# A change to a kernel

A Trainium2 kernel in raw Bass. Each change is traced through the code before it is run; then its result is given, and at the end why.

## The inputs

From the reference program:

~~~python
D_MODEL = 1024
BATCH = 1
SEQ = 256
DEPTH = 2
N_HEADS = 16
HEAD_DIM = D_MODEL // N_HEADS
ROPE_THETA = 10000.0
NORM_EPS = 1e-6
PLE_DIM = 256
N_MIXERS = 2
N_MOBA_LAYERS = (DEPTH + 1) // 2
N_NSA_LAYERS = DEPTH // 2
NEG_INF = -1e30
FORCE_SCORE = 1e30
MOBA_BLOCK = 256
MOBA_TOPK = 3
MOBA_Q_CHUNK = 16
MOBA_IN = 4 * D_MODEL
NSA_KV_GROUPS = 4
NSA_HEADS_PER_GROUP = N_HEADS // NSA_KV_GROUPS
NSA_KV_DIM = NSA_KV_GROUPS * HEAD_DIM
NSA_N_BRANCH = 3
CMP_LEN = 32
CMP_STRIDE = 16
CMP_HIDDEN = 4 * HEAD_DIM
SEL_BLOCK = 64
SEL_TOPN = 16
WINDOW = 512
NSA_Q_CHUNK = 64
NSA_IN = D_MODEL + 2 * NSA_N_BRANCH * NSA_KV_DIM + NSA_N_BRANCH * N_HEADS + D_MODEL
DEPTH_2 = 1
CHUNK = 64
MIX_WIDTH = D_MODEL
LRU_WIDTH = MIX_WIDTH // 2
LRU_BLOCKS = 8
LRU_BLOCK = LRU_WIDTH // LRU_BLOCKS
CONV_WIDTH = 4
LRU_C = 8.0
ATT_WIDTH = MIX_WIDTH - LRU_WIDTH
ATT_HEADS = 8
ATT_HEAD_DIM = ATT_WIDTH // ATT_HEADS
LEFT_CHUNKS = 8
BAND_CHUNKS = LEFT_CHUNKS + 1
REL_CLIP = 128
MEM_LEN = 256
def setup_inputs(seed=0):
    out = dict(first_inputs(seed))
    for name, value in second_inputs(seed + 1).items():
        if name != "x":
            out[name + "_2"] = value
    return out
def setup_inputs(seed=0):
    import zlib
    import numpy as np
    out = dict(_drawn_inputs(seed))
    spreads = {}
    factors = {'norm_gain': 6.655,
     'moba_q_gain': 8.0,
     'moba_k_gain': 8.0,
     'nsa_q_gain': 8.0,
     'nsa_k_gain': 8.0,
     'ple_gate_gain': 64.0,
     'gate_a_b_2': 64.0,
     'gate_x_b_2': 64.0,
     'norm_grp_a_2': 30.632,
     'norm_grp_b_2': 32.336,
     'norm_cross_2': 8.0,
     'norm_mem_2': 8.0,
     'norm_ffn_2': 28.376,
     'norm_final_2': 7.966,
     'norm_mix_2': 8.0,
     'conv_b_2': 8.0,
     'expert_u_2': 2.77}
    for name, (base, spread) in spreads.items():
        noise = np.random.default_rng([zlib.crc32(name.encode()), seed]).standard_normal(out[name].shape)
        drawn = base * np.exp(spread * noise) if base else spread * noise
        out[name] = __import__('jax').numpy.asarray(drawn.astype(out[name].dtype))
    for name, factor in factors.items():
        out[name] = (out[name] * factor).astype(out[name].dtype)
    return out
~~~

## The kernel

This version passes the check below. Parts that the changes do not touch are left out, as marked.

~~~python
import numpy as np
import concourse.bass as bass
from concourse import mybir
from contextlib import ExitStack
FP32 = mybir.dt.float32
F32R = mybir.dt.float32r
U32 = mybir.dt.uint32
ALU = mybir.AluOpType
ACT = mybir.ActivationFunctionType
AX = mybir.AxisListType
P = 128
T = 256
TT = T // P
D = 1024
KT = D // P
CW = 512
HEADS, HD = 16, 64
GROUPS = 4
EPS = 1e-6
# ... lines 20 to 22 left out
RING = 4
# ... lines 24 to 29 left out
MEM_HEADS, MEM_HD = 4, 256
# ... lines 31 to 34 left out
def first_of(name):
    return STREAM.index(name)
TAKER = ["V" if s in ("moba_out", "nsa_out", "mix_out", "mem_o") else "-" if s == "cmp" else "A" for s in STREAM]
def taken_before(c, who):
    return 2 * sum(1 for s in TAKER[:max(c, 0)] if s == who)
def columns(**widths):
    at, out = 0, {}
# ... lines 42 to 45 left out
KEEP, NKEEP = columns(ident=128, iota=128, iota16=16)
TAB, NTAB = columns(cos=2 * 64, sin=2 * 64, cmp_cos=64, cmp_sin=64, causal=256, zeros=256,
                    cmp_mask=2 * 4 * 128, chunk_mask=256, half=2)
NORMS = ["norm0", "ple_gain0", "norm1", "ple_gain1", "mix", "grp", "mem", "cross", "ffn"]
SML, NSML = columns(**{n: 8 for n in NORMS}, moba_q=64, moba_k=64, nsa_q=64, nsa_k1=64, nsa_k2=64, nsa_k0=64,
                    conv_w=16, conv_b=4, gate_a_b=4, gate_x_b=4, lam=4, pe=32, pT=2 * 2 * 256)
FRT, NFRT = columns(bias=8 * 256, wp=2 * 2048, w2=256, glw=8 * 48, bd=2 * 4 * 128)
def build(nc, x_d, mem_d, keep_d, tab_d, sml_d, frt_d, final_d, w_d, sk_d, ex_d, out_d):
    ctx = ExitStack()
    with ctx:
        def sb(name, shape, dt=FP32):
            return ctx.enter_context(nc.sbuf_tensor(name, shape, dt))
        def sem(name):
            return ctx.enter_context(nc.semaphore(name))
# ... lines 60 to 68 left out
        gact = sb("gact", [P, 2, T])
# ... lines 70 to 77 left out
        R = arena[:, base:base + 8192]
        rows = R.rearrange("p (t n) -> p t n", t=TT)
        QT = arena[:, base + 8192:base + 10240].rearrange("p (b t) -> p b t", t=T)
        KTb = arena[:, base + 10240:base + 12288].rearrange("p (b t) -> p b t", t=T)
        OR = arena[:, base + 12288:base + 14336].rearrange("p (t n) -> p t n", t=TT)
        S = arena[:, base + 14336:base + 16384]
        at_tab = base + 16384
        tab = arena[:, at_tab:at_tab + NTAB]
        sml = arena[:, at_tab + NTAB:at_tab + NTAB + NSML]
        frt = arena[:, at_tab + NTAB + NSML:at_tab + NTAB + NSML + NFRT]
# ... lines 88 to 93 left out
        def sm(name):
            return tb(name, SML, sml)
# ... lines 96 to 99 left out
        cosT = tb("cos").rearrange("p (t d) -> p t d", t=TT)
        sinT = tb("sin").rearrange("p (t d) -> p t d", t=TT)
        cmp_mask = tb("cmp_mask").rearrange("p (t g n) -> p t g n", t=TT, g=GROUPS)
        pT = sm("pT").rearrange("p (l k t) -> p l k t", l=2, k=2)
# ... lines 104 to 108 left out
        ss, var, root, rinv, tmp = (sc8[:, 16 * i:16 * i + 16] for i in range(5))
        mx = sc8[:, 80:84]
        sums = sc8[:, 84:96]
        rsum = sc8[:, 192:196]
        x_scale = sc8[:, 196:198]
        x_scale2 = sc8[:, 198:200]
        gl = sc8[:, 96:192].rearrange("p (t n) -> p t n", t=TT)
# ... lines 116 to 121 stand in the diff
        sk_loaded, final_loaded = sem("sk_loaded"), sem("final_loaded")
        hi_ready, lo_ready = sem("hi_ready"), sem("lo_ready")
        hThi_ready = sem("hThi_ready")
        hTlo_pool, hTlo_dve = sem("hTlo_pool"), sem("hTlo_dve")
        ftlo_pool, ftlo_dve = sem("ftlo_pool"), sem("ftlo_dve")
        uhi_ready, ulo_ready, vhi_ready, vlo_ready, ghi_ready, glo_ready = (
            sem(n) for n in ("uhi_ready", "ulo_ready", "vhi_ready", "vlo_ready", "ghi_ready", "glo_ready"))
        hotA, hotG, hotB, x_kept = sem("hotA"), sem("hotG"), sem("hotB"), sem("x_kept")
        ex_loaded = [sem(f"ex_loaded{i}") for i in range(XRING)]
        proj_done, takenA, takenV = sem("proj_done"), sem("takenA"), sem("takenV")
        rows_ready, tr_done, tr_taken = sem("rows_ready"), sem("tr_done"), sem("tr_taken")
        ss_ready, var_ready, root_ready = sem("ss_ready"), sem("var_ready"), sem("root_ready")
        scale_ready = sem("scale_ready")
        s_done, m_ready, p_ready, pt_done, pt_ready, o_done, o_taken = (
            sem(n) for n in ("s_done", "m_ready", "p_ready", "pt_done", "pt_ready", "o_done", "o_taken"))
        ple_done, ple_taken = sem("ple_done"), sem("ple_taken")
# ... lines 138 to 144 stand in the diff
        bias_ready = sem("bias_ready")
        sc_done, top_ready, g_exp = sem("sc_done"), sem("top_ready"), sem("g_exp")
        hot_ready, wt_done, wt_taken = sem("hot_ready"), sem("wt_done"), sem("wt_taken")
        a_done, a_gelu, g_ready, v_done = sem("a_done"), sem("a_gelu"), sem("g_ready"), sem("v_done")
        out_ready, out_stored = sem("out_ready"), sem("out_stored")
        vchain, achain = sem("vchain"), sem("achain")
        block = ctx.enter_context(nc.Block())
        odd_moba = [rows[:, b // 4, 256 * (b % 4):256 * (b % 4) + T] for b in range(8)]
        odd_nsa = [rows[:, b // 2, 1024 + 256 * (b % 2):1024 + 256 * (b % 2) + T] for b in range(4)]
        odd_nsa.append(rows[:, 0, 1536:1536 + T])
# ... lines 155 to 198 left out
        def groups_mem():
            for h0 in range(0, MEM_HEADS, 2):
                for t in range(TT):
                    jobs = [dict(q=[QT[:, 2 * h + k, P * t:P * t + P] for k in range(2)],
                                 k=[KTb[:, 2 * h + k, :] for k in range(2)], nk=T, mask=tb("zeros"),
                                 scale=MEM_HD ** -0.5,
# ... lines 205 to 208 left out
        for groups in (groups_moba, groups_nsa, groups_chunk, groups_mem):
            FIRST_JOB.append(n_jobs)
            PHASES.append([])
            for g in groups():
                for slot, j in enumerate(g["jobs"]):
# ... lines 214 to 216 left out
        def sum_of(j):
            at = 4 * (j["number"] % 3) + j["slot"]
            return sums[:, at:at + 1]
        def destinations(c):
# ... lines 221 to 226 stand in the diff
            if s == "mix_in":
                if i == 4:
                    return [vmix[:, t, :] for t in range(TT)]
                if i == 0:
# ... lines 231 to 235 left out
            if s in ("mem_k", "mem_q", "query"):
                dst = {"mem_k": KTb, "mem_q": QT, "query": QP}[s]
                return [dst[:, 4 * i + 2 * j:4 * i + 2 * j + 2, :] for j in range(2)]
# ... lines 239 to 244 stand in the diff
        xc = R[:, 1056:2080].rearrange("p (b t) -> p b t", b=4)
        gg = R[:, 2080:3104].rearrange("p (b t) -> p b t", b=4)
        ri = R[:, 3104:5152].rearrange("p (g b t) -> p g b t", g=2, b=4)
        la = R[:, 5152:6176].rearrange("p (b t) -> p b t", b=4)
        lb = R[:, 6176:7200].rearrange("p (b t) -> p b t", b=4)
        iota4 = tb("iota", KEEP, keep).unsqueeze(1).to_broadcast([P, 4, P])
# ... lines 251 to 255 left out
        V16 = tab[:, 0:512].rearrange("p (t b n) -> p t b n", t=TT, b=16)
        I16u = tab[:, 512:1024].bitcast(U32).rearrange("p (t b n) -> p t b n", t=TT, b=16)
        I16 = tab[:, 1024:1536].rearrange("p (t b n) -> p t b n", t=TT, b=16)
        TS = S[:, 768:896].rearrange("p (h n) -> p h n", h=PH)
        POS = S[:, 896:1024].bitcast(U32).rearrange("p (h n) -> p h n", h=PH)
# ... lines 261 to 270 left out
        twice = QT.rearrange("p b t -> p (b t)").rearrange("p (t n) -> p t n", t=TT)
        cmp_rows = KTb[:, 5, :]
        def tr_rows(src, out, gain):
            for t in range(TT):
                for h in range(2):
                    yield dict(blocks=[src[:, t, P * (4 * h + b):P * (4 * h + b) + P] for b in range(4)],
                               at=(slice(None), slice(4 * h, 4 * h + 4), slice(P * t, P * t + P)),
                               out=out[:, 4 * h:4 * h + 4, P * t:P * t + P],
                               gain=None if gain is None else sm(gain)[:, 4 * h:4 * h + 4], rows=t + 1)
# ... lines 280 to 329 left out
        def tr_base(name):
            i = NAMES.index(name)
            return sum(len(g) for _, g, _ in TR[:i]), sum(r for _, _, r in TR[:i])
        def tr_all(name):
            return tr_base(name)[0] + len(TR[NAMES.index(name)][1])
        final = arena[:, 0:D]
        @block.sync
        def _(sp_):
            sp_.dma_start(x, x_d).then_inc(x_loaded, 16)
            sp_.dma_start(keep[:, :], keep_d).then_inc(tab_loaded, 16)
            sp_.dma_start(sml, sml_d).then_inc(tab_loaded, 16)
            def load(u):
                if u >= RING:
                    sp_.wait_ge(lo_ready, u - RING + 1)
                sp_.dma_start(slots[u % RING], w_d[u]).then_inc(w_loaded[u % RING], 16)
# ... lines 345 to 352 stand in the diff
                    sp_.dma_start(OR, mem_d).then_inc(mem_loaded, 16)
                if u == 2 * first_of("query"):
                    sp_.wait_ge(o_done, FIRST_JOB[3] + len(PHASES[3]))
                    sp_.dma_start(subk.rearrange("p b n -> p (b n)"), sk_d).then_inc(sk_loaded, 16)
                load(u)
            sp_.wait_ge(wt_done, T // 4)
            for i in range(XRING):
                sp_.dma_start(xslots[i], ex_d[i]).then_inc(ex_loaded[i], 16)
            ex_rounds = ex_d[2:].rearrange("(g j) p n -> j g p n", j=XBODY)
            for i in range(XRING, 2 + XBODY):
                sp_.wait_ge(vlo_ready, i - XRING + 1)
                sp_.dma_start(xslots[i % XRING], ex_d[i]).then_inc(ex_loaded[i % XRING], 16)
            with sp_.Fori(1, (N_KEYS - 2) // XBODY) as g:
                for j in range(XBODY):
                    sp_.wait_ge(vlo_ready, g * XBODY + (2 + j - XRING + 1))
                    sp_.dma_start(xslots[(2 + j) % XRING], ex_rounds[j, bass.ds(g, 1)].rearrange("o p n -> (o p) n"))\
                       .then_inc(ex_loaded[(2 + j) % XRING], 16)
            sp_.wait_ge(a_done, N_KEYS)
            sp_.wait_ge(g_ready, N_KEYS)
            sp_.dma_start(final, final_d).then_inc(final_loaded, 16)
            sp_.wait_ge(out_ready, 1)
            sp_.dma_start(out_d, x).then_inc(out_stored, 16)
            sp_.wait_ge(out_stored, 16)
# ... lines 376 to 382 left out
        def _(pe):
            mm = nc.tensor.matmul
            def transposes(name):
                groups, signals = tr_base(name)
                for i, g in enumerate(TR[NAMES.index(name)][1]):
                    n = groups + i
                    pe.wait_ge(rows_ready, signals + g["rows"])
# ... lines 390 to 401 left out
            def project(c):
                if c >= 2:
                    if taken_before(c - 1, "A"):
                        pe.wait_ge(takenA, taken_before(c - 1, "A"))
                    if taken_before(c - 1, "V"):
                        pe.wait_ge(takenV, taken_before(c - 1, "V"))
                for half in range(2):
# ... lines 409 to 414 left out
                    for i, j in order:
# ... lines 416 to 422 left out
                        for k in range(KT):
                            first, final = i == 0 and k == 0, i == 2 and k == KT - 1
                            if c in ACROSS:
                                last = mm(bank[2 * (c % 2) + half][:, T * j:T * j + T], w[:, k, P * j:P * j + P],
                                          h[:, k, :], start=first, stop=final)
                            else:
                                last = mm(bank[2 * (c % 2) + j][:, UC * half:UC * half + UC],
# ... lines 430 to 434 left out
                    project(c)
            def activations(name):
                pe.wait_ge(hThi_ready, parts_all(name))
                stage[0] = name
            def ple(layer):
                if layer == 0:
                    pe.wait_ge(frt_loaded, 32)
                for half in range(2):
                    project(first_of(f"ple{layer}") + half)
                    for t in range(TT):
                        n = 4 * layer + 2 * half + t
                        if n >= 2:
                            pe.wait_ge(ple_taken, n - 1)
                        for k in range(2):
                            last = mm(bank[6 + t][:, :], pT[:, layer, k, P * t:P * t + P],
                                      wp[:, layer, k, CW * half:CW * half + CW], start=(k == 0), stop=(k == 1))
                        last.then_inc(ple_done, 1)
            def attention(phase):
                jobs, n0 = PHASES[phase], FIRST_JOB[phase]
                for i in range(len(jobs) + 3):
                    if i < len(jobs):
# ... lines 456 to 458 left out
                        for k in range(len(j["q"])):
                            last = mm(bank[6 + n % 2][:, 0:j["nk"]], j["q"][k], j["k"][k], start=(k == 0),
                                      stop=(k == len(j["q"]) - 1))
                        last.then_inc(s_done, 1)
                    if 0 <= i - 2 < len(jobs):
                        j, n = jobs[i - 2], n0 + i - 2
                        pe.wait_ge(p_ready, n + 1)
                        for b in range(j["nk"] // P):
                            last = nc.tensor.transpose(bank[4 + n % 2][:, P * b:P * b + P],
                                                       Psb[n % 3][:, P * b:P * b + P], ident)
                        last.then_inc(pt_done, 1)
                    if i >= 3:
# ... lines 471 to 476 left out
                        for b in range(nb):
                            last = mm(bank[2 + j["number"] % 2][:, dv * j["slot"]:dv * (j["slot"] + 1)], PTsb[n % 2][:, b, :], j["v"][b], start=(b == 0),
                                      stop=(b == nb - 1))
                        last.then_inc(o_done, 1)
            pe.wait_ge(tab_loaded, 32)
            transposes("norm0")
            activations("norm0")
            project_all("moba_in")
            transposes("moba_q")
            transposes("moba_k")
            pe.wait_ge(tr_taken, tr_all("moba_k"))
            pe.wait_ge(takenA, taken_before(first_of("moba_out"), "A"))
            attention(0)
            transposes("moba_o")
# ... lines 491 to 498 left out
            for t in range(TT):
                for k in range(KT):
                    last = mm(bank[6][:, 48 * t:48 * t + 48], hT[:, k, P * t:P * t + P], glw[:, k, :],
                              start=(k == 0), stop=(k == KT - 1))
            last.then_inc(gl_done, 1)
            c = first_of("nsa_in")
# ... lines 505 to 519 stand in the diff
                for half in range(2):
                    u = 2 * (first_of("cmp") + v) + half
                    pe.wait_ge(hi_ready, u + 1)
                    pe.wait_ge(lo_ready, u + 1)
                    wh, wl = (w[:, half, :].rearrange("p (a n) -> p a n", a=8) for w in (whi, wlo))
                    for i, (f, w) in enumerate(((FThi, wh), (FThi, wl), (FTlo, wh))):
                        if i == 2:
                            pe.wait_ge((ftlo_pool, ftlo_dve)[half], v + 1)
                        for a in range(8):
                            last = mm(bank[6 + v][:, 0:256], f[:, 8 * half + a, :], w[:, a, :],
                                      start=(half == 0 and a == 0 and i == 0), stop=(half == 1 and a == 7 and i == 2))
                    last.then_inc(proj_done, 1)
                transposes(("nsa_q", "nsa_k")[v])
# ... lines 533 to 544 left out
            pe.wait_ge(cmp_ready, 1)
# ... lines 546 to 568 left out
            pe.wait_ge(takenA, taken_before(first_of("mix_out"), "A"))
# ... lines 570 to 581 left out
            pe.wait_ge(takenA, taken_before(first_of("mem_o"), "A"))
# ... lines 583 to 589 left out
            for q in range(5):
                if q < 4:
                    project(first_of("query") + q)
                if q > 0:
                    pe.wait_ge(takenA, taken_before(first_of("query") + q, "A"))
# ... lines 595 to 624 left out
            def out_tile(j, final):
                for t in range(TT):
                    for h in range(2):
                        at = slice(D + CW * h, D + CW * h + CW)
# ... lines 629 to 647 left out
        def _(pool):
            G = nc.gpsimd
            before = {2 * first_of(chunk) + (2 if first_of(chunk) else 1): stage for stage, chunk in SPLIT.items()}
            for u in range(2 * NCHUNK):
                if u in before:
                    n0 = parts_before(before[u])
                    for i, g in enumerate(TR[NAMES.index(before[u])][1][:2]):
                        pool.wait_ge(hThi_ready, n0 + i + 1)
                        G.tensor_tensor(hTlo[g["at"]], hT[g["at"]], hThi[g["at"]], ALU.subtract).then_inc(hTlo_pool, 1)
# ... lines 657 to 661 left out
                G.tensor_tensor(wlo[:, u % 2, :], slots[u % RING], whi[:, u % 2, :], ALU.subtract).then_inc(lo_ready, 1)
# ... lines 663 to 675 left out
        def _(act):
            A = nc.scalar.activation
            count = [0, 0, 0]
            def step(ins):
                count[0] += 1
                ins.then_inc(achain, 1)
                act.wait_ge(achain, count[0])
            def roots(n):
                count[1] += 1
                act.wait_ge(var_ready, count[1])
                A(root[:, 0:n], var[:, 0:n], ACT.Sqrt).then_inc(root_ready, 1)
# ... lines 687 to 694 left out
            def split():
# ... lines 696 to 699 left out
                act.wait_ge(w_loaded[u % RING], 16 * (u // RING + 1))
                if u >= 2:
                    act.wait_ge(proj_done, u - 1)
                A(whi[:, u % 2, :], slots[u % RING], ACT.Copy).then_inc(hi_ready, 1)
# ... lines 704 to 706 left out
            def take(c, func=ACT.Copy, scale=1.0):
                if c not in ACROSS:
                    split_on(c)
                for j, dst in enumerate(destinations(c)):
                    if c in ACROSS:
# ... lines 712 to 717 stand in the diff
                        A(dst, src, func, scale=half_of[:, 0:1])
                        A(QT[:, 4 + 2 * j:6 + 2 * j, :], src, func, scale=half_of[:, 1:2]).then_inc(takenA, 1)
                    else:
                        A(dst, src, func, scale=scale if isinstance(scale, float) else scale[:, j:j + 1]).then_inc(takenA, 1)
            def take_all(name, func=ACT.Copy, scale=1.0):
                for c in range(first_of(name), first_of(name) + STREAM.count(name)):
                    take(c, func, scale)
            def attention(phase):
                jobs, n0 = PHASES[phase], FIRST_JOB[phase]
                for i in range(len(jobs) + 2):
                    if i < len(jobs):
# ... lines 729 to 732 left out
                        A(Psb[n % 3][:, 0:j["nk"]], Msb[n % 2][:, 0:j["nk"]], ACT.Exp, bias=mx[:, n % 4:n % 4 + 1],
                          scale=-1.0, accum_out=sum_of(j)).then_inc(p_ready, 1)
                    if i >= 2:
# ... lines 736 to 739 left out
                        A(PTsb[n % 2][:, 0:j["nk"] // P, :],
                          bank[4 + n % 2][:, 0:j["nk"]].rearrange("p (b q) -> p b q", q=P), ACT.Copy).then_inc(pt_ready, 1)
            act.wait_ge(x_loaded, 16)
            squares(x, D, scratch=OR[:, 0])
            split()
            split()
            roots(2)
# ... lines 747 to 754 stand in the diff
            attention(0)
            for c in range(2):
                split_on(first_of("moba_out") + c)
            act.wait_ge(takenV, taken_before(first_of("ple0"), "V"))
            squares(x, D, scratch=OR[:, 0])
            roots(2)
# ... lines 761 to 764 left out
            roots(2)
            act.wait_ge(scale_ready, 3)
            act.wait_ge(gl_done, 1)
            for t in range(TT):
                last = A(gl[:, t, :], bank[6][:, 48 * t:48 * t + 48], ACT.Exp, scale=x_scale2[:, t:t + 1])
# ... lines 770 to 777 stand in the diff
                A(hid[v], bank[6 + v][:, 0:256], ACT.Gelu_apprx_tanh).then_inc(hid_gelu, 1)
            for v in range(2):
                act.wait_ge(hidT_done, v + 1)
                A(hidT[v], bank[6 + v][:, 256:512], ACT.Copy).then_inc(hidT_ready, 1)
            roots(1)
            act.wait_ge(takenA, taken_before(first_of("cmp"), "A"))
            act.wait_ge(tr_done, tr_all("nsa_k"))
            A(rows[:, :, 0:1024], rows[:, :, 2560:3584], ACT.Tanh, scale=0.5).then_inc(z_ready, 1)
# ... lines 786 to 788 left out
            act.wait_ge(takenV, taken_before(first_of("ple1"), "V"))
            squares(x, D, scratch=OR[:, 0])
            roots(2)
# ... lines 792 to 795 left out
            act.wait_ge(lam_v, 1)
            A(sp[:, 1, :], sp[:, 0, :], ACT.Exp, scale=-1.0).then_inc(lam_a, 1)
            act.wait_ge(lam_v, 2)
            A(sp[:, 3, :], sp[:, 2, :], ACT.Ln).then_inc(lam_a, 1)
            roots(2)
            c = first_of("mix_in")
            act.wait_ge(frt_loaded, 32)
            take(c)
            take(c + 1, ACT.Gelu_apprx_tanh)
            act.wait_ge(lam_v, 3)
            for g in range(2):
                act.wait_ge(ri_done, g + 1)
                for b in range(4):
                    last = A(ri[:, g, b, :], bank[6 + b // 2][:, T * (b % 2):T * (b % 2) + T], ACT.Exp, scale=-1.0,
# ... lines 810 to 826 left out
            act.wait_ge(takenV, taken_before(first_of("mem_k"), "V"))
# ... lines 828 to 835 left out
            act.wait_ge(takenV, taken_before(first_of("query"), "V"))
# ... lines 837 to 853 left out
            def gate_row(r, gate):
                A(onehot[:, r, 0, 3, :], onehot[:, r, 0, 3, :], ACT.Copy, scale=gate).then_inc(hotG, 1)
            def w_out(r, to):
                A(to, bank[6 + r % 2][:, :].rearrange("p (t n) -> p t n", t=4), ACT.Copy).then_inc(wt_taken, 1)
# ... lines 858 to 874 left out
            def gelu(i):
                A(gact[:, i % 2, :], bank[4 + i % 2][:, 0:T], ACT.Gelu_apprx_tanh).then_inc(a_gelu, 1)
            def hi_v(i):
                A(whi[:, i % 2, D:2 * D], xslots[i % XRING][:, D:2 * D], ACT.Copy).then_inc(vhi_ready, 1)
            def hi_g(i):
                A(ghi[:, i % 2, :], gact[:, i % 2, :], ACT.Copy).then_inc(ghi_ready, 1)
# ... lines 881 to 903 left out
        def _(dve):
            V = nc.vector
            count = [0, 0]
            def step(ins):
                count[0] += 1
                ins.then_inc(vchain, 1)
                dve.wait_ge(vchain, count[0])
            def rsqrt(n, inv):
                count[1] += 1
                V.tensor_scalar(var[:, 0:n], ss[:, 0:n], inv, EPS, ALU.mult, ALU.add).then_inc(var_ready, 1)
# ... lines 914 to 920 left out
            def row_norm(src, dst, width, parts, signal=rows_ready):
# ... lines 922 to 924 left out
                for t in range(TT):
                    for q in range(parts):
                        at = slice(width * q, width * q + width)
# ... lines 928 to 936 left out
            def take_transposed(name):
                n0 = tr_base(name)[0]
                for i, g in enumerate(TR[NAMES.index(name)][1]):
# ... lines 940 to 942 left out
                    src = bank[4 + n % 2][:, 0:P * nb].rearrange("p (b q) -> p b q", b=nb)
                    if "odd" in g:
                        V.tensor_scalar(g["out"], src, half_of[:, 0:1], None, ALU.mult)
                        if len(g["odd"].shape) == 4:
                            src = src.rearrange("p (a b) q -> p a b q", a=2)
                        V.tensor_scalar(g["odd"], src, half_of[:, 1:2], None, ALU.mult).then_inc(tr_taken, 1)
                    elif g["gain"] is None:
                        V.tensor_copy(g["out"], src).then_inc(tr_taken, 1)
# ... lines 951 to 953 left out
                    if name in SPLIT:
                        dve.wait_ge(tr_taken, n + 1)
                        V.tensor_copy(hThi[g["at"]], hT[g["at"]]).then_inc(hThi_ready, 1)
                dve.wait_ge(tr_taken, tr_all(name))
                if name in SPLIT:
                    dve.wait_ge(hThi_ready, parts_all(name))
                    for g in TR[NAMES.index(name)][1][2:]:
                        V.tensor_tensor(hTlo[g["at"]], hT[g["at"]], hThi[g["at"]], ALU.subtract).then_inc(hTlo_dve, 1)
            def head_norm_rope(seg, n, gain, cos, sin, last_signal=None):
                k = n * HD
                step(V.tensor_tensor(S[:, 0:k].rearrange("p (h d) -> p h d", h=n), seg, seg, ALU.mult))
                step(V.tensor_reduce(ss[:, 0:n], S[:, 0:k].rearrange("p (h d) -> p h d", h=n), AX.X, ALU.add))
                V.tensor_tensor(cosg, cos, gain, ALU.mult)
                V.tensor_tensor(sing[:, 0:32], sin[:, 0:32], gain[:, 32:64], ALU.mult)
                step(V.tensor_tensor(sing[:, 32:64], sin[:, 32:64], gain[:, 0:32], ALU.mult))
                rsqrt(n, 1.0 / HD)
                step(V.tensor_tensor(seg, seg, rinv[:, 0:n].unsqueeze(2).to_broadcast([P, n, HD]), ALU.mult))
                a = S[:, 0:k].rearrange("p (h d) -> p h d", h=n)
                b = S[:, 1024:1024 + k].rearrange("p (h d) -> p h d", h=n)
                V.tensor_tensor(a, seg, cosg.unsqueeze(1).to_broadcast([P, n, HD]), ALU.mult)
                V.tensor_tensor(b[:, :, 0:32], seg[:, :, 32:64], sing[:, 0:32].unsqueeze(1).to_broadcast([P, n, 32]), ALU.mult)
                step(V.tensor_tensor(b[:, :, 32:64], seg[:, :, 0:32], sing[:, 32:64].unsqueeze(1).to_broadcast([P, n, 32]), ALU.mult))
                last = V.tensor_tensor(seg, a, b, ALU.add)
                if last_signal is None:
# ... lines 978 to 983 stand in the diff
                    if not (0 <= i < len(jobs) and jobs[i]["ends"]):
                        return None
                    j = jobs[i]
                    k, dv, at = len(j["group"]["jobs"]), j["v"][0].shape[-1], 4 * (j["number"] % 3)
                    return (j, j["group"]["gates"], rsum[:, 0:k], sums[:, at:at + k],
                            bank[2 + j["number"] % 2][:, 0:k * dv].rearrange("p (j d) -> p j d", j=k),
                            gact[:, 0, 0:min(k * dv, T)].rearrange("p (j d) -> p j d", j=k))
# ... lines 991 to 993 left out
                for i in range(len(jobs) + 4):
# ... lines 995 to 1008 left out
                    if i < len(jobs):
# ... lines 1010 to 1014 left out
                        V.tensor_tensor_reduce(out=Msb[n % 2][:, 0:j["nk"]], in0=bank[6 + n % 2][:, 0:j["nk"]],
                                               in1=j["mask"], scale=-j["scale"], scalar=1e29 * j["scale"],
                                               op0=ALU.add, op1=ALU.min, accum_out=mx[:, c:c + 1]).then_inc(m_ready, 1)
# ... lines 1018 to 1022 left out
                    if second:
                        j, gates, factor, total, o, weighted = second
                        dve.wait_ge(o_done, n0 + i - 2)
                        V.tensor_tensor(j["group"]["out"] if gates is None else weighted, o,
                                        factor.unsqueeze(2).to_broadcast(list(o.shape)), ALU.mult).then_inc(o_taken, 1)
# ... lines 1028 to 1033 left out
            def silu_gate(layer, zcol, at):
# ... lines 1035 to 1037 left out
                for t in range(TT):
                    step(V.scalar_tensor_tensor(th[:, t], th[:, t], 1.0, z[:, t], ALU.add, ALU.mult))
                    V.scalar_tensor_tensor(OR[:, t, :], OR[:, t, :], 0.5, th[:, t], ALU.mult, ALU.mult).then_inc(rows_ready, 1)
            def add_to_x(name):
                for i in range(2):
                    c = first_of(name) + i
                    for t in range(TT):
                        dve.wait_ge(proj_done, 2 * c + 2)
                        at = slice(CW * i, CW * i + CW)
                        V.tensor_tensor(x[:, t, at], x[:, t, at], bank[2 * (c % 2) + t][:, :], ALU.add).then_inc(takenV, 1)
                dve.wait_ge(takenV, taken_before(first_of(name) + 2, "V"))
            def ple(layer):
                c0 = first_of(f"ple{layer}")
                for half in range(2):
                    for t in range(TT):
                        dve.wait_ge(ple_done, 4 * layer + 2 * half + t + 1)
                        dve.wait_ge(takenA, taken_before(c0 + half, "A") + t + 1)
                        g = rows[:, t, CW * half:CW * half + CW]
                        at = slice(CW * half, CW * half + CW)
                        step(V.scalar_tensor_tensor(g, g, 1.0, bank[6 + t][:, :], ALU.add, ALU.mult))
                        V.scalar_tensor_tensor(x[:, t, at], g, 0.5, x[:, t, at], ALU.mult, ALU.add).then_inc(ple_taken, 1)
                dve.wait_ge(ple_taken, 4 * layer + 4)
            dve.wait_ge(x_loaded, 16)
            dve.wait_ge(tab_loaded, 32)
# ... lines 1062 to 1074 stand in the diff
            silu_gate(0, 3072, 1024)
            take_transposed("moba_o")
            add_to_x("moba_out")
            dve.sem_inc(rows_ready, 2)
# ... lines 1079 to 1081 left out
            dve.sem_inc(rows_ready, 2)
            take_transposed("norm1")
            row_scale(-1.0)
            dve.wait_ge(gl_exp, 1)
            step(V.tensor_scalar(gl[:, :, :], gl[:, :, :], 1.0, None, ALU.add))
# ... lines 1087 to 1125 stand in the diff
                dve.wait_ge(proj_done, 2 * (first_of("cmp") + v))
                V.tensor_copy(FThi, FT[v]).then_inc(ft_ready, 1)
                dve.wait_ge(ft_ready, v + 1)
                V.tensor_tensor(FTlo[:, 8:16], FT[v][:, 8:16], FThi[:, 8:16], ALU.subtract).then_inc(ftlo_dve, 1)
# ... lines 1130 to 1132 left out
                take_transposed(("nsa_q", "nsa_k")[v])
            for v in range(2):
                dve.wait_ge(cmp_done, v + 1)
                step(V.tensor_copy(cmp_rows[:, HD * v:HD * v + HD], bank[6 + v][:, 0:HD]))
            head_norm_rope(cmp_rows[:, 0:HD].unsqueeze(1), 1, sm("nsa_k0"), tb("cmp_cos"), tb("cmp_sin"))
            step(V.tensor_copy(cmp_rows[:, 128:256].rearrange("p (b d) -> p b d", b=2),
                               cmp_rows[:, 0:HD].unsqueeze(1).to_broadcast([P, 2, HD])))
            dve.sem_inc(cmp_ready, 1)
            dve.sem_inc(rows_ready, 1)
# ... lines 1142 to 1146 left out
            dve.sem_inc(rows_ready, 2)
# ... lines 1148 to 1150 left out
            lam = sm("lam")
# ... lines 1152 to 1154 left out
            V.tensor_scalar(sp[:, 2, :], sp[:, 1, :], 1.0, None, ALU.add).then_inc(lam_v, 1)
            dve.wait_ge(lam_v, 2)
            step(V.tensor_scalar(sp[:, 0, :], sp[:, 2, :], -1.0, None, ALU.add))
            step(V.tensor_tensor(sp[:, 0, :], sp[:, 1, :], sp[:, 0, :], ALU.subtract))
            step(V.reciprocal(tmp[:, 0:4], sp[:, 2, :]))
            step(V.tensor_tensor(sp[:, 0, :], sp[:, 0, :], tmp[:, 0:4], ALU.mult))
            dve.wait_ge(lam_a, 2)
            step(V.tensor_tensor(sp[:, 0, :], sp[:, 0, :], sp[:, 3, :], ALU.add))
            step(V.tensor_scalar(tmp[:, 0:4], lam, -1.0, 0.0, ALU.mult, ALU.max))
            step(V.tensor_tensor(sp[:, 0, :], sp[:, 0, :], tmp[:, 0:4], ALU.add))
            step(V.tensor_scalar(sp[:, 1, :], sp[:, 0, :], 4.0, None, ALU.mult))
            V.tensor_scalar(sp[:, 4, :], sm("gate_a_b"), -1.0, None, ALU.mult)
            V.tensor_scalar(sp[:, 5, :], sm("gate_x_b"), -1.0, None, ALU.mult).then_inc(lam_v, 1)
            row_norm(x, OR, D, 1)
            last = V.scalar_tensor_tensor(bias, bias, 1.0 / SCALE, tb("chunk_mask").unsqueeze(1).to_broadcast([P, 8, 256]),
                                          ALU.mult, ALU.add)
            last.then_inc(bias_ready, 1)
            dve.wait_ge(bias_ready, 1)
            take_transposed("mix")
            step(V.memset(xpad[:, :, 0:3], 0.0))
            c = first_of("mix_in")
            dve.wait_ge(takenA, taken_before(c + 1, "A"))
            cw = sm("conv_w").rearrange("p (b j) -> p b j", b=4)
            for b in range(4):
                last = V.tensor_scalar(xc[:, b, :], xpad[:, b, 3:259], cw[:, b, 3:4], sm("conv_b")[:, b:b + 1], ALU.mult, ALU.add)
            step(last)
            for j in range(3):
                for b in range(4):
                    last = V.scalar_tensor_tensor(xc[:, b, :], xpad[:, b, j:j + T], cw[:, b, j:j + 1], xc[:, b, :],
                                                  ALU.mult, ALU.add)
# ... lines 1185 to 1205 left out
            dve.wait_ge(takenA, taken_before(c + 2, "A"))
            V.tensor_tensor(la, lb, gg, ALU.mult).then_inc(rows_ready, 1)
            take_transposed("y")
            attention(2)
            dve.sem_inc(y_ready, 1)
# ... lines 1211 to 1218 left out
            dve.sem_inc(rows_ready, 2)
# ... lines 1220 to 1245 left out
            for t in range(TT):
# ... lines 1247 to 1252 left out
                V.tensor_tensor(E, TS, TS[:, :, 0:1].to_broadcast([P, PH, 16]), ALU.subtract).then_inc(top_ready, 1)
# ... lines 1254 to 1269 left out
                V.tensor_tensor(SEL[:, 2, :].rearrange("p (h n) -> p h n", h=PH), E,
                                rinv[:, 0:8].unsqueeze(2).to_broadcast([P, PH, 16]), ALU.mult).then_inc(rows_ready, 1)
# ... lines 1272 to 1288 left out
            def finish_tile(i, ge, weights):
                ge(a_gelu, i + 1)
                V.tensor_tensor(gact[:, i % 2, :], gact[:, i % 2, :], weights, ALU.mult).then_inc(g_ready, 1)
# ... lines 1292 to 1295 left out
                V.tensor_tensor(glo[:, i % 2, :], gact[:, i % 2, :], ghi[:, i % 2, :], ALU.subtract).then_inc(glo_ready, 1)
# ... lines 1297 to 1319 left out
def constant_tables():
    tab, kept = np.zeros((P, NTAB), np.float32), np.zeros((P, NKEEP), np.float32)
    def put(name, a):
        to, at = (kept, KEEP[name]) if name in KEEP else (tab, TAB[name])
# ... lines 1324 to 1353 left out
def kernel(**inputs):
# ... lines 1355 to 1359 left out
    def chunk(w):
# ... lines 1361 to 1382 left out
    for name, g in dict(moba_q=f["moba_q_gain"][0], moba_k=f["moba_k_gain"][0], nsa_q=f["nsa_q_gain"][0],
                        nsa_k1=f["nsa_k_gain"][0, 1], nsa_k2=f["nsa_k_gain"][0, 2],
# ... lines 1385 to 1392 left out
    frt = np.zeros((P, NFRT), np.float32)
# ... lines 1394 to 1401 left out
    for g, name in enumerate(("gate_a_w_2", "gate_x_w_2")):
        for b in range(8):
            lo = 64 * (b % 2)
# ... lines 1405 to 1408 left out
    tab, kept = constant_tables()
# ... lines 1410 to 1419 left out
~~~

## The check

Each version is built for the chip and then run in the instruction-level simulator with its race detector on. The run must end, and the outputs must be finite and agree with the reference within bounds. A version can fail by a data race, a semaphore race, a deadlock, NaN or inf, wrong values, a read of memory that it has not written, or a refusal by the build. The simulator fills memory that was never written with NaN and refuses most reads of bytes that still belong to an earlier tile.

## Change 1, to the kernel above

~~~diff
--- before.py
+++ after.py
@@ -116,6 +116,8 @@
         sp = gact[:, 1, 128:152].rearrange("p (a b) -> p a b", b=4)
         cosg = gact[:, 0, 0:64]
         sing = gact[:, 0, 64:128]
+        turn_tab = [gact[:, i, :].rearrange("p (t d) -> p t d", t=TT) for i in range(2)]
+        sq = [S[:, 1024 * i:1024 * i + 1024].rearrange("p (t n) -> p t n", t=TT) for i in range(2)]
         bank = [ctx.enter_context(nc.psum_tensor(f"bank{i}", [P, 512], FP32)) for i in range(8)]
         w_loaded = [sem(f"w_loaded{i}") for i in range(RING)]
         x_loaded, tab_loaded, frt_loaded, mem_loaded = sem("x_loaded"), sem("tab_loaded"), sem("frt_loaded"), sem("mem_loaded")
@@ -138,7 +140,8 @@
         z_ready, gl_done, gl_exp = sem("z_ready"), sem("gl_done"), sem("gl_exp")
         ft_ready, hid_gelu, hidT_done, hidT_ready, cmp_done = (
             sem(n) for n in ("ft_ready", "hid_gelu", "hidT_done", "hidT_ready", "cmp_done"))
-        kv_rows_ready, cmp_ready = sem("kv_rows_ready"), sem("cmp_ready")
+        cmp_ready = sem("cmp_ready")
+        sq_ready, roped = sem("sq_ready"), sem("roped")
         dup_done, dup_taken = sem("dup_done"), sem("dup_taken")
         lam_a, lam_v, xc_ready, ri_done, ri_exp, u_ready, t_ready, y_ready = (
             sem(n) for n in ("lam_a", "lam_v", "xc_ready", "ri_done", "ri_exp", "u_ready", "t_ready", "y_ready"))
@@ -221,6 +224,8 @@
             s, i = STREAM[c], c - first_of(STREAM[c])
             if s in ("moba_in", "nsa_in"):
                 at = [0, 512, 1024, 1536, 2048, 2560, 3072, 3584][i]
+                if s == "nsa_in" and i == 0:
+                    return [twice[:, t, :].rearrange("p (g b d) -> p g b d", b=2, d=HD) for t in range(TT)]
                 if s == "nsa_in" and i < 3:
                     at = [1024, 0, 512][i]
                 return [rows[:, t, at:at + CW] for t in range(TT)]
@@ -239,6 +244,10 @@
             if s in ("ple0", "ple1"):
                 return [rows[:, t, CW * i:CW * i + CW] for t in range(TT)]
             raise ValueError(s)
+        ROPED = [first_of("moba_in") + i for i in range(4)] + [first_of("nsa_in") + i for i in range(1, 5)]
+        ROPE_COLS = [512] * 6 + [256] * 2
+        ROPE_GAIN = ["moba_q"] * 2 + ["moba_k"] * 2 + ["nsa_q"] * 2 + ["nsa_k1", "nsa_k2"]
+        ROPE_SMALL = [bank[6]] * 4 + [bank[7]] * 4
         ACROSS = {c for c in range(NCHUNK) if STREAM[c] in ("mem_k", "mem_q", "query")
                   or (STREAM[c] == "mix_in" and c - first_of("mix_in") < 4)}
         xpad = R[:, 0:4 * 260].rearrange("p (b t) -> p b t", b=4)
@@ -345,8 +354,9 @@
             for u in range(RING):
                 load(u)
             sp_.dma_start(tab, tab_d).then_inc(frt_loaded, 16)
-            sp_.dma_start(frt, frt_d).then_inc(frt_loaded, 16)
             for u in range(RING, 2 * NCHUNK):
+                if u == RING + 4:
+                    sp_.dma_start(frt, frt_d).then_inc(frt_loaded, 16)
                 if u == 2 * first_of("mem_k"):
                     sp_.wait_ge(tr_done, tr_all("grp"))
                     sp_.wait_ge(y_ready, 1)
@@ -505,15 +515,15 @@
             for i in range(7):
                 project(c + i)
                 if 1 <= i < 5:
-                    pe.wait_ge(kv_rows_ready, 2)
+                    pe.wait_ge(takenA, taken_before(c + 1, "A"))
                     pe.wait_ge(gl_exp, 1)
+                    if i > 1:
+                        pe.wait_ge(dup_taken, 4 * (i - 1))
                     for n in (2 * i - 2, 2 * i - 1):
-                        if n >= 2:
-                            pe.wait_ge(dup_taken, 2 * (n - 1))
                         for t in range(TT):
-                            last = nc.tensor.transpose(bank[6 + n % 2][:, P * t:P * t + P],
+                            last = nc.tensor.transpose(bank[6][:, T * (n % 2) + P * t:T * (n % 2) + P * t + P],
                                                        twice[:, t, P * n:P * n + P], ident)
-                        last.then_inc(dup_done, 1)
+                    last.then_inc(dup_done, 1)
             pe.wait_ge(dup_taken, 2 * 2 * GROUPS)
             for v in range(2):
                 pe.wait_ge(ft_ready, v + 1)
@@ -712,6 +722,14 @@
                         split()
                     act.wait_ge(proj_done, 2 * c + (j + 1 if c in ACROSS else 2))
                     src = bank[2 * (c % 2) + j][:, :]
+                    if c in ROPED:
+                        n = ROPED.index(c)
+                        if n >= 2 and j == 0:
+                            act.wait_ge(roped, n - 1)
+                        A(sq[n % 2][:, j, 0:ROPE_COLS[n]], src[:, 0:ROPE_COLS[n]], ACT.Square,
+                          scale=scale[:, j:j + 1]).then_inc(sq_ready, 1)
+                    if c == first_of("nsa_in"):
+                        src = src.rearrange("p (g d) -> p g d", d=HD).unsqueeze(2).to_broadcast([P, 8, 2, HD])
                     if c in ACROSS:
                         src = src.rearrange("p (b t) -> p b t", b=2)
                     if c == first_of("mix_in") + 3:
@@ -747,8 +765,6 @@
             act.wait_ge(scale_ready, 1)
             for c in range(8):
                 take(c, scale=x_scale)
-                if 2 <= c < 6:
-                    roots(HEADS)
             act.wait_ge(takenA, taken_before(first_of("moba_out"), "A"))
             act.wait_ge(tr_done, tr_all("moba_k"))
             A(rows[:, :, 1024:2048], rows[:, :, 3072:4096], ACT.Tanh, scale=0.5).then_inc(z_ready, 1)
@@ -770,8 +786,6 @@
             last.then_inc(gl_exp, 1)
             for i in range(7):
                 take(first_of("nsa_in") + i, scale=x_scale)
-                for n in {2: [HEADS], 3: [HEADS], 4: [GROUPS, GROUPS], 5: [GROUPS, GROUPS]}.get(i, []):
-                    roots(n)
             for v in range(2):
                 split_on(first_of("cmp") + v)
                 act.wait_ge(proj_done, 2 * (first_of("cmp") + v + 1))
@@ -978,6 +992,49 @@
                     step(last)
                 else:
                     last.then_inc(last_signal, 1)
+            def turn_tables(n):
+                g, to = ROPE_SMALL[n][:, 64:128], turn_tab[n // 2 % 2 if n < 6 else n % 2]
+                step(V.tensor_copy(g, sm(ROPE_GAIN[n])))
+                V.tensor_tensor(to[:, :, 0:64], cosT, g.unsqueeze(1).to_broadcast([P, TT, 64]), ALU.mult)
+                V.tensor_tensor(to[:, :, 64:96], sinT[:, :, 0:32], g[:, 32:64].unsqueeze(1).to_broadcast([P, TT, 32]), ALU.mult)
+                step(V.tensor_tensor(to[:, :, 96:128], sinT[:, :, 32:64], g[:, 0:32].unsqueeze(1).to_broadcast([P, TT, 32]),
+                                     ALU.mult))
+            def rope_chunk(n, at):
+                c, heads = ROPED[n], ROPE_COLS[n] // HD
+                k, y = TT * heads, ROPE_SMALL[n][:, 0:TT * heads]
+                to = turn_tab[n // 2 % 2 if n < 6 else n % 2]
+                seg = rows[:, :, at:at + HD * heads].rearrange("p t (h d) -> p t h d", d=HD)
+                a = sq[n % 2][:, :, 0:HD * heads].rearrange("p t (h d) -> p t h d", d=HD)
+                turned = [bank[4 + t][:, 0:HD * heads].rearrange("p (h d) -> p h d", d=HD) for t in range(TT)]
+                dve.wait_ge(sq_ready, TT * (n + 1))
+                step(V.tensor_reduce(ss[:, 0:k].rearrange("p (t h) -> p t h", t=TT), a, AX.X, ALU.add))
+                step(V.tensor_scalar(var[:, 0:k], ss[:, 0:k], 1.0 / HD, EPS, ALU.mult, ALU.add))
+                step(V.tensor_scalar(root[:, 0:k].bitcast(U32), var[:, 0:k].bitcast(U32), 1, None, ALU.logical_shift_right))
+                V.tensor_scalar(y.bitcast(U32), root[:, 0:k].bitcast(U32), -1.0, float(0x5f3759df), ALU.mult, ALU.add)
+                step(V.tensor_scalar(var[:, 0:k], var[:, 0:k], -0.5, None, ALU.mult))
+                for i in range(3):
+                    step(V.tensor_tensor(tmp[:, 0:k], var[:, 0:k], y, ALU.mult))
+                    step(V.tensor_tensor(tmp[:, 0:k], tmp[:, 0:k], y, ALU.mult))
+                    step(V.scalar_tensor_tensor(y, tmp[:, 0:k], 1.5, y, ALU.add, ALU.mult))
+                dve.wait_ge(takenA, taken_before(c + 1, "A"))
+                for t in range(TT):
+                    last = V.tensor_tensor(turned[t], seg[:, t], y[:, heads * t:heads * t + heads].unsqueeze(2)
+                                           .to_broadcast([P, heads, HD]), ALU.mult)
+                step(last)
+                for t in range(TT):
+                    last = V.tensor_tensor(a[:, t], turned[t], to[:, t, 0:64].unsqueeze(1).to_broadcast([P, heads, HD]), ALU.mult)
+                step(last)
+                for t in range(TT):
+                    for lo, at_ in ((0, 96), (32, 64)):
+                        last = V.tensor_tensor(turned[t][:, :, lo:lo + 32], turned[t][:, :, lo:lo + 32],
+                                               to[:, t, at_:at_ + 32].unsqueeze(1).to_broadcast([P, heads, 32]), ALU.mult)
+                step(last)
+                for t in range(TT):
+                    for lo in (0, 32):
+                        last = V.tensor_tensor(seg[:, t, :, lo:lo + 32], a[:, t, :, lo:lo + 32],
+                                               turned[t][:, :, 32 - lo:64 - lo], ALU.add)
+                last.then_inc(roped, 1)
+                dve.wait_ge(roped, n + 1)
             def attention(phase):
                 jobs, n0 = PHASES[phase], FIRST_JOB[phase]
                 def ended(i):
@@ -1062,13 +1119,13 @@
             dve.sem_inc(rows_ready, 2)
             take_transposed("norm0")
             row_scale(1.0)
-            dve.wait_ge(frt_loaded, 32)
-            for s, gain in enumerate(("moba_q", "moba_k")):
-                for t in range(TT):
-                    dve.wait_ge(takenA, 4 * (s + 1))
-                    seg = rows[:, t, 1024 * s:1024 * s + 1024].rearrange("p (h d) -> p h d", h=HEADS)
-                    head_norm_rope(seg, HEADS, sm(gain), cosT[:, t, :], sinT[:, t, :])
-                    dve.sem_inc(rows_ready, 1)
+            dve.wait_ge(frt_loaded, 16)
+            for n in range(4):
+                if n % 2 == 0:
+                    turn_tables(n)
+                rope_chunk(n, 512 * n)
+                if n % 2 == 1:
+                    dve.sem_inc(rows_ready, 2)
             take_transposed("moba_q")
             take_transposed("moba_k")
             attention(0)
@@ -1087,39 +1144,22 @@
             step(V.reciprocal(gl[:, :, :], gl[:, :, :]))
             for v in range(2):
                 V.memset(FT[v], 0.0)
-            def rope(at, n, gain, chunk, t):
-                dve.wait_ge(takenA, taken_before(first_of("nsa_in") + chunk + 1, "A"))
-                seg = rows[:, t, at:at + HD * n].rearrange("p (h d) -> p h d", h=n)
-                head_norm_rope(seg, n, sm(gain), cosT[:, t, :], sinT[:, t, :])
             def blocks(n):
                 v, g = n // GROUPS, n % GROUPS
                 pe_tab = sm("pe")[:, 16 * v:16 * v + 16]
-                dve.wait_ge(dup_done, n + 1)
+                dve.wait_ge(dup_done, n // 2 + 1)
                 for b in range(2):
                     lo = slice(HD * b, HD * b + HD)
-                    full = bank[6 + n % 2][lo, b:b + 1]
+                    full = bank[6][lo, T * (n % 2) + b:T * (n % 2) + b + 1]
                     src = bass.AP(full.tensor, full.offset, [full.ap[0], [2, 16], [CMP_STRIDE, NCMP]])
                     V.tensor_tensor(FT[v][lo, :, 32 * g:32 * g + NCMP], src,
                                     pe_tab[lo, :].unsqueeze(2).to_broadcast([HD, 16, NCMP]), ALU.add).then_inc(dup_taken, 1)
-            dve.wait_ge(takenA, taken_before(first_of("nsa_in") + 1, "A"))
-            for t in range(TT):
-                V.tensor_copy(twice[:, t, :].rearrange("p (g b d) -> p g b d", b=2, d=HD),
-                              rows[:, t, 1024:1536].rearrange("p (g d) -> p g d", d=HD).unsqueeze(2).to_broadcast([P, 8, 2, HD])).then_inc(kv_rows_ready, 1)
-            dve.wait_ge(kv_rows_ready, 2)
-            blocks(0)
-            blocks(1)
-            rope(0, HEADS, "nsa_q", 2, 0)
-            blocks(2)
-            blocks(3)
-            rope(0, HEADS, "nsa_q", 2, 1)
-            blocks(4)
-            blocks(5)
-            rope(1536, GROUPS, "nsa_k1", 3, 0)
-            rope(1536, GROUPS, "nsa_k1", 3, 1)
-            blocks(6)
-            blocks(7)
-            rope(2048, GROUPS, "nsa_k2", 4, 0)
-            rope(2048, GROUPS, "nsa_k2", 4, 1)
+            for n, at in ((4, 0), (5, 512), (6, 1536), (7, 2048)):
+                if n != 5:
+                    turn_tables(n)
+                blocks(2 * n - 8)
+                blocks(2 * n - 7)
+                rope_chunk(n, at)
             dve.sem_inc(rows_ready, 2)
             dve.wait_ge(dup_taken, 2 * 2 * GROUPS)
             for v in range(2):
~~~

### Trace

1. The diff, in order.
 - New views: `turn_tab` over gact and `sq` over S (two of [P,2,512]).
 - Semaphores: `kv_rows_ready` goes; `sq_ready` and `roped` come.
 - `destinations` sends nsa_in chunk 0 to `twice` (QT).
 - ROPED, ROPE_COLS, ROPE_GAIN and ROPE_SMALL (bank 6, then bank 7) are new.
 - Sync: the `frt` DMA moves from before the weight loop to u == RING + 4, still on `frt_loaded`.
 - PE: the duplicating transposes use bank 6 only, one `dup_done` per pair.
 - ACT: `take` squares ROPED chunks into `sq`; the `roots` calls go.
 - DVE: `turn_tables` and `rope_chunk` are new (banks 4 and 5 as `turned`); the moba and nsa loops are rewritten, and `frt_loaded` is waited at 16 instead of 32.

2. Views. sq[0] is S columns 0 to 1023 and sq[1] is 1024 to 2047; S is 2048 wide. turn_tab[i] is 2 x 128 = 256 = T columns. ss, var, root and tmp have 16 columns; k = 2 x 8 = 16 for 512 columns and 8 for 256. All fit.

3. Root counts. ACT loses 4 calls in moba and 1+1+2+2 = 6 in nsa. DVE loses 2 x 2 = 4 and 2+2+2 = 6 `rsqrt` calls. Both counters shift equally, so later `var_ready` waits still pair.

4. Operands. The Trainium skill's page on PSUM says VectorE may take at most one tensor input from PSUM. seg * y, tmp * y, `scalar_tensor_tensor(y, tmp, 1.5, y)` and turned * to each have one. The U32 write to y is 4 bytes wide. The bit trick goes through fp32, so low bits are lost, but three Newton steps absorb that.

5. Arithmetic. var becomes -0.5v, and y(1.5 - 0.5vy²) is the right step. For the low half, a[0:32] is added to turned[32:64], which was scaled by to[64:96] = sin[0:32]*g[32:64]; this matches `sing`. The high half mirrors it.

6. Duplicating transposes. i = 1 fills bank 6 columns 0 to 511 with n = 0, 1; dup_done = 1; blocks(0) and blocks(1) wait for 1 and add 4 to dup_taken. i = 2 waits dup_taken 4; i = 4 waits 12. The last blocks(6), blocks(7) wait dup_done 4 and reach 16 = 2*2*GROUPS. `twice` is written by ACT for t = 0, 1, and PE waits takenA for the chunk. ROPE_SMALL uses bank 7 here, apart from bank 6. Closed.

7. ACT and DVE over `sq`. n = 2 waits roped 1, n = 3 waits roped 2, n = 7 waits roped 6; DVE waits sq_ready 2(n+1). DVE does not depend on ACT beyond chunk n before signalling roped, so no cycle appears. Closed.

8. Does `dve.wait_ge(frt_loaded, 16)` identify the tab load? Two DMAs raise that semaphore: `sp_.dma_start(tab, tab_d).then_inc(frt_loaded, 16)` and `sp_.dma_start(frt, frt_d).then_inc(frt_loaded, 16)`. The old wait was for 32, the sum. PE in `ple` and ACT at mix still wait for 32.

9. Could the new position order frt behind tab, or behind the wait? Sync issues tab after loads 0 to 3. Then load(4) waits lo_ready 1 and load(7) waits lo_ready 4; then frt goes out. lo_ready 4 means Pool finished u = 3, which needs whi for u = 3, which needs proj_done 2, the two halves of chunk 0. That chain runs through x, keep, sml, weights and the norm0 transposes. None of these reads tab, and no wait on Sync names `frt_loaded`.

10. Does the chain include the DVE wait? DVE's order is `take_transposed("norm0")`, `row_scale(1.0)`, then the wait. Even if ACT's split of u = 3 comes after scale_ready 1, that signal precedes the wait. So frt can be issued while DVE has not passed the wait and tab is still in flight.

11. Does the queue help? The Trainium skill's DMA page says completion is not FIFO per issuing engine, and that two DMAs in flight sharing a semaphore can fill a count before the earlier has landed. So 16 can be made of increments from tab, frt or a mix. After it `turn_tables(0)` reads cosT and sinT in tab. The wait can be met by different increments.

12. Contrast inside the kernel: each weight slot has its own `w_loaded`, reissued only behind lo_ready, and `tab_loaded` is waited only at its total, 32. The new 16 is the only partial wait on two unordered DMAs.

13. Banks 4 and 5. `rope_chunk` writes and reads bank 4 + t, and PE `transposes` fill bank 4 + n % 2, as `take_transposed` shows. Can they meet? After n = 1 DVE issues `dve.sem_inc(rows_ready, 2)`, which satisfies moba_q's rows, while n = 2 and n = 3 still use banks 4 and 5.

14. What holds PE back? `project_all("moba_in")` precedes `transposes("moba_q")`. project(7) waits takenA through chunk 6, and ACT's chunk 3 waited roped 2, so only n = 0 and n = 1 are ordered before. Nothing printed on PE or ACT waits for roped 3 or 4 until nsa_in. Lines 390 to 401 are left out, but a wait for tr_taken there would cover only earlier transposes. PE's write to bank 4 and DVE's n = 3 use are therefore unordered on the printed lines; chunks 4 to 7 of projection may merely make it late in time.

15. Bank 6 as y in moba: attention(0) on PE waits tr_taken for all of moba_k, which DVE takes after rope n = 3. Closed.

16. Weighing. Two faults stand: the partial wait on `frt_loaded`, met at the first rope, and the unordered use of banks 4 and 5, met only after chunk 7's projection. The first comes earlier, and its two DMAs and its wait are printed. The forecast is a semaphore race at `frt_loaded`, with the PSUM race as the next most likely report.

Verdict before the run: it fails with a semaphore race (chance of passing: 12 in 100).

### Result

The version failed with a semaphore race.

~~~text
SemaphoreRace: SP (I-68) increments semaphore 106:frt_loaded from 16 to 32 and is not ordered after DVE (I-9077)'s wait for it >= 16, which can be met by SP (I-59) (incremented it to 16) and also by this update: on hardware the wait may pass after either.
~~~

## Trying a fix

Step 11 found this: SP (I-59) is the tab load, SP (I-68) the moved frt load, DVE (I-9077) the wait at 16. The repair issues frt after tab's sixteen increments, keeping waits at 32 true. Step 14's early moba_q `rows_ready` signal is mended too.

~~~diff
--- before.py
+++ after.py
@@ -357,4 +357,5 @@
             for u in range(RING, 2 * NCHUNK):
                 if u == RING + 4:
+                    sp_.wait_ge(frt_loaded, 16)
                     sp_.dma_start(frt, frt_d).then_inc(frt_loaded, 16)
                 if u == 2 * first_of("mem_k"):
@@ -1125,6 +1126,5 @@
                     turn_tables(n)
                 rope_chunk(n, 512 * n)
-                if n % 2 == 1:
-                    dve.sem_inc(rows_ready, 2)
+            dve.sem_inc(rows_ready, 4)
             take_transposed("moba_q")
             take_transposed("moba_k")
~~~

Sync cannot raise `frt_loaded` past 16 until tab has landed, so the second increment is ordered after those counted. Tab's DMA waits for nothing in the frt path, hence no cycle. The four `rows_ready` increments now follow roped 4, keeping PE off banks 4 and 5 during the ropes; the total is unchanged. Left-out lines and the numerics of the fp32 bit trick remain the main risks. Chance of passing: 80 in 100.

The patched version passed the check.

The run confirms that the two edits together pass; it was not run on a chip. Sync's wait cures the semaphore race: the wait at 16 now counts tab's increments alone. It gives up the overlap of frt, and of the weight loads behind it, with a tab load still in flight. A separate semaphore for tab would keep that overlap. No run tested the `rows_ready` edit alone, so its need is not proven; the trace's argument for it rests partly on left-out lines of `transposes`.

## Why change 1 failed

The deciding rule is the message's own, from the simulator's race detector: an increment that can meet a wait has to be ordered after that wait, or after the increments that the wait counted. Before the change these lines were protected by waiting for 32, the sum of both loads.

A chip is exposed too: completion is not FIFO per issuing engine, so DVE could read cosT and sinT before tab lands. The window is narrow, since tab is issued well before frt (not run).

The trace in hindsight. The forecast was right. Steps 8 to 11 decided it.

One step is false. Step 14 says "project(7) waits takenA through chunk 6"; `taken_before(c - 1, "A")` at c = 7 counts chunks 0 to 5, a takenA of 12. Its conclusion survives, since chunk 3 still waited roped 2.

Step 14's second fault, PE against DVE on banks 4 and 5, rests partly on left-out lines in `transposes`. Neither run settles it: the first stopped at the semaphore race, and the patched version signals `rows_ready` only after the fourth rope.

To carry over. When a change lowers a wait on a semaphore that two DMAs raise, check that the later DMA is issued only after that wait or after the earlier DMA has landed; otherwise the smaller count does not say which transfer landed.
